# Hybrid transformer block: two gated FFNs, linear recurrence, windowed attention

A Trainium2 kernel in Tile, and a series of changes to it. Each change is traced through the code, then its result is given.

The kernel streams every weight in `worder` through three raw buffers, splits each into a high and a low F32R part, and forms each full product as three matmuls into PSUM banks. Feature-major activations live in the single-slot tags `uh` and `ul`, and the larger intermediates share fifteen slots of the tag `b8`. Epilogues, recurrence chunks and attention blocks are generators: `start` runs one to its first `yield`, and each `tick()` counts every live one down and resumes it at zero. Semaphores are derived from the order in which the code reads and writes tiles, so a read written before its producer is not held back for it.

## The inputs

The reference program's inputs, by name, type and shape:

~~~text
x: float32 [1, 512, 1024]
ffn1_pre_g: float32 [1, 1024]
ffn1_w_gu: float32 [1, 1024, 5632]
ffn1_w_down: float32 [1, 2816, 1024]
ffn1_post_g: float32 [1, 1024]
mix_pre_g: float32 [1, 1024]
w_in: float32 [1, 1024, 5632]
conv_w: float32 [1, 4, 1024]
conv_b: float32 [1, 1024]
lru_w_a: float32 [1, 16, 64, 64]
lru_b_a: float32 [1, 1024]
lru_w_x: float32 [1, 16, 64, 64]
lru_b_x: float32 [1, 1024]
lru_lambda: float32 [1, 1024]
attn_sinks: float32 [1, 16]
w_proj_lru: float32 [1, 1024, 1024]
w_proj_attn: float32 [1, 1024, 1024]
w_out: float32 [1, 1024, 1024]
mix_post_g: float32 [1, 1024]
ffn2_pre_g: float32 [1, 1024]
ffn2_w_gu: float32 [1, 1024, 5632]
ffn2_w_down: float32 [1, 2816, 1024]
ffn2_post_g: float32 [1, 1024]
~~~

## The kernel

This version passes the check below.

~~~python
from contextlib import ExitStack
import concourse.bass as bass
import concourse.tile as tile
from concourse import mybir
from concourse.masks import make_identity
from concourse._compat import with_exitstack
F32 = mybir.dt.float32
F32R = mybir.dt.float32r
AF = mybir.ActivationFunctionType
ALU = mybir.AluOpType
AX = mybir.AxisListType
PSUM = bass.MemoryType.PSUM
DRAM = bass.MemoryType.DRAM
P = 128
Y0, Y1 = 2, 1
T = 512
NT = T // P
D = 1024
KD = D // P
FF = 2816
KF = FF // P
EPS = 1e-6
NH = 16
NKV = 4
HD = 64
SQRT_2_PI = 0.7978845608028654
GELU_C = 0.044715
@with_exitstack
def hybrid_block_kernel(ctx, tc, x, gains, gu1, dn1, w_x, w_gate, w_qkv, w_gl, w_ga, w_pl, w_pa,
                        w_o, gu2, dn2, vecs, bd, sinks, rope, mask, out):
    nc = tc.nc
    V, A, G, PE, SP = nc.vector, nc.scalar, nc.gpsimd, nc.tensor, nc.sync
    const = ctx.enter_context(tc.tile_pool(name="const", bufs=1))
    upool = ctx.enter_context(tc.tile_pool(name="upool", bufs=1))
    big = ctx.enter_context(tc.tile_pool(name="big", bufs=15))
    rawp = ctx.enter_context(tc.tile_pool(name="rawp", bufs=3))
    t4p = ctx.enter_context(tc.tile_pool(name="t4p", bufs=5))
    t2p = ctx.enter_context(tc.tile_pool(name="t2p", bufs=10))
    small = ctx.enter_context(tc.tile_pool(name="small", bufs=8))
    psum = ctx.enter_context(tc.tile_pool(name="psum", bufs=8, space=PSUM))
    dram = ctx.enter_context(tc.tile_pool(name="dram", bufs=1, space=DRAM))
    def bank(name):
        return psum.tile([P, 512], F32, name=name, tag="bank")
    def t4(name, dtype=F32):
        return t4p.tile([P, 1024], dtype, name=name, tag="t4")
    def t2(name, dtype=F32):
        return t2p.tile([P, 512], dtype, name=name, tag="t2")
    def b8(name, shape, dtype=F32):
        return big.tile(shape, dtype, name=name, tag="b8")
    def sm(name, n=1):
        return small.tile([P, n], F32, name=name, tag=f"sm{n}")
    worder = []
    for gu, dn in ((gu1, dn1), (gu2, dn2)):
        worder += [gu[j, i] for j in range(KF) for i in range(2)]
        worder += [dn[c] for c in range(KF)]
        if gu is gu1:
            worder += [w_x[c] for c in range(4)] + [w_qkv[0, i] for i in range(4)]
            worder += [w_x[c] for c in range(4, 8)] + [w_qkv[1, i] for i in range(4)]
            worder += [w_gate[c] for c in range(8)] + [w_qkv[2, i] for i in range(4)]
            worder += [w[c] for c in range(8) for w in (w_gl, w_pl)]
            worder += [w[c] for c in range(8) for w in (w_ga, w_pa)]
            worder += [w_o[c] for c in range(8)]
    AHEAD = 2
    RAHEAD = 3
    raws = []
    wready = []
    wdma = []
    wpos = [0]
    def wload(upto):
        while len(raws) < min(upto, len(worder)):
            n = len(raws)
            raw = rawp.tile([P, 1024], F32, name=f"wraw{n}", tag="wraw")
            wdma.append(SP.dma_start(raw, worder[n]))
            raws.append(raw)
    def wsplit(upto):
        while len(wready) < min(upto, len(worder)):
            n = len(wready)
            w = b8(f"w{n}", [P, 2, 1024], F32R)
            A.copy(w[:, 0, :], raws[n])
            V.tensor_tensor(out=w[:, 1, :], in0=raws[n], in1=w[:, 0, :].bitcast(F32), op=ALU.subtract)
            wready.append((w[:, 0, :], w[:, 1, :]))
            wload(n + 1 + RAHEAD)
    def wget():
        i = wpos[0]
        wpos[0] += 1
        wsplit(i + 1 + AHEAD)
        return wready[i]
    live = []
    def start(gen):
        n = next(gen, None)
        if n is not None:
            live.append([gen, n])
    def tick():
        for item in list(live):
            item[1] -= 1
            if item[1] <= 0:
                n = next(item[0], None)
                if n is None:
                    live.remove(item)
                else:
                    item[1] = n
    def mm3(o, ah, al, bh, bl, start, stop):
        PE.matmul(o, lhsT=ah, rhs=bh, start=start, stop=False)
        PE.matmul(o, lhsT=ah, rhs=bl, start=False, stop=False)
        PE.matmul(o, lhsT=al, rhs=bh, start=False, stop=stop)
    def gain_pair(i, n, name):
        t = b8(name, [P, 2, D])
        for j in range(n):
            (SP if name == "g_pre1" else A).dma_start(t[:, j, :], gains[i + j].partition_broadcast(P))
        return t[:, 0, :], t[:, 1, :]
    xv = x.rearrange("(t p) d -> t p d", p=P)
    ov = out.rearrange("(t p) d -> t p d", p=P)
    xin = []
    for t in range(NT):
        xt = b8(f"x_{t}", [P, 2, D])
        SP.dma_start(xt[:, 0, :], xv[t])
        xin.append(xt)
        if t == 0:
            g_pre = gain_pair(0, 1, "g_pre1")[0]
        if t >= 1:
            wload(t)
    ident = const.tile([P, P], F32, name="ident")
    make_identity(nc, ident)
    mhalf = const.tile([P, 1], F32, name="mhalf")
    G.memset(mhalf, -0.5)
    def rstd(ms, name):
        r = sm(name)
        G.tensor_tensor(out=r, in0=ms, in1=mhalf, op=ALU.pow)
        return r
    def new_u(name):
        uh = upool.tile([P, KD, T], F32R, name=f"{name}h", tag="uh")
        ul = upool.tile([P, KD, T], F32R, name=f"{name}l", tag="ul")
        return uh, ul
    def normalise(h, un, t, g, name):
        ms = sm(f"{name}ms{t}")
        A.activation(un, h, AF.Square, scale=1.0 / 32.0, accum_out=ms)
        me = sm(f"{name}me{t}")
        V.tensor_scalar_add(me, ms, EPS)
        r = rstd(me, f"{name}r{t}")
        V.scalar_tensor_tensor(out=un, in0=h, scalar=r, in1=g, op0=ALU.mult, op1=ALU.mult)
        return un
    def to_features(un, t, u, name):
        uh, ul = u
        for half in range(2):
            b = bank(f"{name}tp{t}{half}")
            for i in range(4):
                k = 4 * half + i
                PE.transpose(out=b[:, i * P:(i + 1) * P], in_=un[:, k * P:(k + 1) * P], identity=ident)
            bv = b.rearrange("p (k t) -> p k t", k=4)
            sl = (slice(None), slice(4 * half, 4 * half + 4), slice(t * P, (t + 1) * P))
            A.copy(uh[sl], bv)
            V.tensor_tensor(out=ul[sl], in0=bv, in1=uh[sl].bitcast(F32), op=ALU.subtract)
    def post_norm(banks, t, g, rh, scale, name, dst=None):
        ms2 = sm(f"{name}ps{t}", 2)
        res, h = rh[:, 0, :], rh[:, 1, :]
        for i in range(2):
            A.activation(h[:, i * 512:(i + 1) * 512], banks[i], AF.Square, scale=1.0 / 32.0,
                         accum_out=ms2[:, i:i + 1])
        me = sm(f"{name}pe{t}")
        V.tensor_scalar(out=me, in0=ms2[:, 0:1], scalar1=ms2[:, 1:2], scalar2=EPS, op0=ALU.add, op1=ALU.add)
        r = rstd(me, f"{name}pr{t}")
        for i in range(2):
            sl = slice(i * 512, (i + 1) * 512)
            V.scalar_tensor_tensor(out=h[:, sl], in0=banks[i], scalar=r, in1=g[:, sl], op0=ALU.mult, op1=ALU.mult)
            if dst is not None:
                V.scalar_tensor_tensor(out=h[:, sl], in0=h[:, sl], scalar=scale, in1=res[:, sl],
                                       op0=ALU.mult, op1=ALU.add)
                (SP if i == 0 else A).dma_start(dst[:, sl], h[:, sl])
        if dst is None:
            V.scalar_tensor_tensor(out=h, in0=h, scalar=scale, in1=res, op0=ALU.mult, op1=ALU.add)
        return h
    def feat_chunk(b, w, u, tok):
        wh, wl = w
        for k in range(KD):
            ks = slice(k * P, (k + 1) * P)
            mm3(b[:, tok], wh[:, ks], wl[:, ks], u[0][:, k, tok], u[1][:, k, tok], k == 0, k == KD - 1)
    ALL = slice(0, T)
    HALVES = (slice(0, T // 2), slice(T // 2, T))
    def first_four(u, name, done):
        first = []
        for i in range(4):
            first.append((wget(), bank(f"{name}{i}")))
        for tok in HALVES:
            for i, (w, b) in enumerate(first):
                feat_chunk(b, w, u, tok)
                tick()
                if tok is HALVES[1]:
                    done(i, b)
    def split_chunk(p, ph, pl, i):
        A.copy(ph[:, i, :], p[:, i, :])
        V.tensor_tensor(out=pl[:, i, :], in0=p[:, i, :], in1=ph[:, i, :].bitcast(F32), op=ALU.subtract)
    def gate_up(u, name):
        ps = []
        sp = []
        def split(c):
            if c % 4 == 0:
                sp.append((b8(f"{name}ph{c // 4}", [P, 4, T], F32R), b8(f"{name}pl{c // 4}", [P, 4, T], F32R)))
            split_chunk(ps[c // 4], *sp[-1], c % 4)
        def chunk(c):
            if c + 2 < KF and c >= 2:
                split(c + 2)
            return sp[c // 4]
        def tail(j, bg, bu):
            if j % 4 == 0:
                ps.append(b8(f"{name}p{j // 4}", [P, 4, T]))
            s = t2(f"{name}s{j}")
            A.activation(s, bg, AF.Tanh, scale=0.5)
            V.scalar_tensor_tensor(out=s, in0=s, scalar=1.0, in1=bg, op0=ALU.add, op1=ALU.mult)
            V.scalar_tensor_tensor(out=ps[-1][:, j % 4, :], in0=s, scalar=0.5, in1=bu, op0=ALU.mult, op1=ALU.mult)
        bs = []
        def done(i, b):
            bs.append(b)
            if i % 2 == 1:
                tail(i // 2, bs[i - 1], b)
        first_four(u, f"{name}f", done)
        for j in range(2, KF):
            bb = []
            for i in range(2):
                w = wget()
                b = bank(f"{name}g{j}{i}")
                feat_chunk(b, w, u, ALL)
                tick()
                bb.append(b)
            tail(j, *bb)
            if j >= KF - 4:
                split(j - KF + 4)
        return chunk
    def token_out(chunk, n, epilogue, name, TAIL=5):
        banks = {}
        def block(t, c, w, half):
            ph, pl = chunks[c]
            ts_ = slice(t * P, (t + 1) * P)
            if (t, half) not in banks:
                banks[t, half] = bank(f"{name}o{t}{half}")
            ns = slice(half * 512, (half + 1) * 512)
            mm3(banks[t, half], ph[:, c % 4, ts_], pl[:, c % 4, ts_], w[0][:, ns], w[1][:, ns], c == 0, c == n - 1)
        chunks = {}
        tail = []
        for c in range(n):
            w = wget()
            chunks[c] = chunk(c)
            if c < n - TAIL:
                for t in range(NT):
                    for half in range(2):
                        block(t, c, w, half)
                tick()
            else:
                tail.append((c, w))
        for t in range(NT):
            for half in range(2):
                for c, w in tail:
                    block(t, c, w, half)
            start(epilogue(t, (banks[t, 0], banks[t, 1])))
            tick()
    def boundary(src, dst, g_post, g_pre, u, scale, name):
        rhs = []
        def residual():
            t = len(rhs)
            if t < NT:
                rh = b8(f"{name}rh{t}", [P, 2, D])
                A.dma_start(rh[:, 0, :], src[t])
                rhs.append(rh)
        residual()
        residual()
        def epilogue(t, banks):
            residual()
            h = post_norm(banks, t, g_post, rhs[t], scale, f"{name}q", dst[t] if g_pre is None else None)
            if g_pre is None:
                return
            un = normalise(h, t4(f"{name}un{t}"), t, g_pre, f"{name}n")
            A.dma_start(dst[t], h)
            yield 3
            to_features(un, t, u, f"{name}n")
        return epilogue
    u1 = new_u("u1")
    def first_norm(t):
        un = normalise(xin[t][:, 0, :], xin[t][:, 1, :], t, g_pre, "n1")
        if t >= 2:
            yield t - 1
        to_features(un, t, u1, "n1")
    for t in range(NT):
        start(first_norm(t))
        if t < 2:
            wsplit(t + 1)
    chunk1 = gate_up(u1, "f1")
    g_post, g_pre = gain_pair(1, 2, "g_b1")
    u2 = new_u("u2")
    hs = [dram.tile([P, D], F32, name=f"h_spill{t}") for t in range(NT)]
    token_out(chunk1, KF, boundary(xv, hs, g_post, g_pre, u2, 0.5, "b1"), "f1")
    vec = const.tile([P, 8, KD], F32, name="vec")
    sink = const.tile([P, NH], F32, name="sink")
    cs = const.tile([P, 2, NT, HD // 2], F32, name="cs")
    msk = const.tile([P, 2 * P], F32, name="msk")
    with tc.issue_after(wdma[2 * KF].ins):
        SP.dma_start(vec, vecs)
        SP.dma_start(sink, sinks.partition_broadcast(P))
        SP.dma_start(cs, rope)
        SP.dma_start(msk, mask)
    hb = const.tile([P, 2, KD], F32, name="hb")
    V.tensor_scalar_mul(hb, vec[:, 5:7, :], 0.5)
    lam = vec[:, 7, :]
    sp = const.tile([P, KD], F32, name="sp")
    z = const.tile([P, KD], F32, name="z")
    q2 = const.tile([P, KD], F32, name="q2")
    A.activation(z, lam, AF.Abs)
    A.activation(z, z, AF.Exp, scale=-1.0)
    V.tensor_scalar_add(q2, z, 2.0)
    V.reciprocal(q2, q2)
    V.tensor_tensor(out=z, in0=z, in1=q2, op=ALU.mult)
    V.tensor_tensor(out=q2, in0=z, in1=z, op=ALU.mult)
    V.tensor_scalar_mul(sp, q2, 1.0 / 17.0)
    for d in range(15, 1, -2):
        V.scalar_tensor_tensor(out=sp, in0=sp, scalar=1.0 / d, in1=q2, op0=ALU.add, op1=ALU.mult)
    V.scalar_tensor_tensor(out=sp, in0=sp, scalar=1.0, in1=z, op0=ALU.add, op1=ALU.mult)
    V.tensor_scalar(out=z, in0=lam, scalar1=-1.0, scalar2=0.0, op0=ALU.mult, op1=ALU.max)
    V.scalar_tensor_tensor(out=sp, in0=sp, scalar=2.0, in1=z, op0=ALU.mult, op1=ALU.add)
    nsp = const.tile([P, KD], F32, name="nsp")
    V.tensor_scalar_mul(nsp, sp, -4.0)
    bdt = []
    for i in range(2):
        raw = t4(f"bdraw{i}")
        A.dma_start(raw, bd[i])
        t = b8(f"bd{i}", [P, 2, D], F32R)
        A.copy(t[:, 0, :], raw)
        V.tensor_tensor(out=t[:, 1, :], in0=raw, in1=t[:, 0, :].bitcast(F32), op=ALU.subtract)
        bdt.append(t)
    def lru_chunk(c, b, a4, m4, bx4, last):
        i = c % 4
        xc = t2(f"xc{c}")
        A.activation(xc, b, AF.Identity, scale=vec[:, 3, c:c + 1], bias=vec[:, 4, c:c + 1])
        for s in range(1, 4):
            V.scalar_tensor_tensor(out=xc[:, s:], in0=b[:, :T - s], scalar=vec[:, 3 - s, c:c + 1], in1=xc[:, s:],
                                   op0=ALU.mult, op1=ALU.add)
        xh, xl = t2(f"xch{c}", F32R), t2(f"xcl{c}", F32R)
        A.copy(xh, xc)
        V.tensor_tensor(out=xl, in0=xc, in1=xh.bitcast(F32), op=ALU.subtract)
        yield Y1 if c >= 4 else Y0
        cb = slice(c * P, (c + 1) * P)
        br, bi = bank(f"r{c}"), bank(f"i{c}")
        mm3(br, bdt[0][:, 0, cb], bdt[0][:, 1, cb], xh, xl, True, True)
        mm3(bi, bdt[1][:, 0, cb], bdt[1][:, 1, cb], xh, xl, True, True)
        tr = t2(f"tr{c}")
        A.activation(tr, br, AF.Tanh, scale=0.5, bias=hb[:, 0, c:c + 1])
        ti = bx4[:, i, :]
        A.activation(ti, bi, AF.Tanh, scale=0.5, bias=hb[:, 1, c:c + 1])
        V.scalar_tensor_tensor(out=ti, in0=ti, scalar=1.0, in1=xc, op0=ALU.add, op1=ALU.mult)
        A.activation(a4[:, i, :], tr, AF.Exp, scale=nsp[:, c:c + 1], bias=nsp[:, c:c + 1])
        A.activation(tr, tr, AF.Tanh, scale=nsp[:, c:c + 1], bias=nsp[:, c:c + 1])
        A.activation(m4[:, i, :], a4[:, i, :], AF.Square)
        V.scalar_tensor_tensor(out=m4[:, i, :], in0=m4[:, i, :], scalar=1.0, in1=tr, op0=ALU.add, op1=ALU.mult)
        if not last:
            return
        yield 1
        V.tensor_scalar_min(m4, m4, 0.0)
        A.activation(m4, m4, AF.Sqrt, scale=-0.25)
        for i in range(4):
            yield 1
            V.tensor_tensor(out=bx4[:, i, :], in0=bx4[:, i, :], in1=m4[:, i, :], op=ALU.mult)
            V.tensor_tensor_scan(out=m4[:, i, :], data0=a4[:, i, :], data1=bx4[:, i, :], initial=0.0,
                                 op0=ALU.mult, op1=ALU.add)
    hl = []
    def x_group(gi):
        a4, m4, bx4 = (b8(f"{n}{gi}", [P, 4, T]) for n in ("la", "lm", "lb"))
        hl.append(m4)
        cr = range(4 * gi, 4 * gi + 4)
        if gi == 0:
            first_four(u2, "x", lambda c, b: start(lru_chunk(c, b, a4, m4, bx4, c == cr[-1])))
        else:
            for c in cr:
                w = wget()
                b = bank(f"x{c}")
                feat_chunk(b, w, u2, ALL)
                tick()
                start(lru_chunk(c, b, a4, m4, bx4, c == cr[-1]))
    def qkv_group(gi, unit=lambda i: None):
        bs = [bank(f"qkv{gi}_{t}") for t in range(NT)]
        for kk in range(4):
            wh, wl = wget()
            for t in range(NT):
                for k2 in range(2):
                    k = 2 * kk + k2
                    ns = slice(k2 * 512, (k2 + 1) * 512)
                    ts_ = slice(t * P, (t + 1) * P)
                    mm3(bs[t], u2[0][:, k, ts_], u2[1][:, k, ts_], wh[:, ns], wl[:, ns], k == 0, k == KD - 1)
            tick()
            unit(kk)
        return bs
    def rotate(b, n, t, name):
        zv = b[:, :n * HD].rearrange("p (h e) -> p h e", e=HD // 2)
        sh = [P, 2 * n, HD // 2]
        za, zb = t2(f"{name}a"), t2(f"{name}b")
        av = za[:, :n * HD].rearrange("p (h e) -> p h e", e=HD // 2)
        bv = zb[:, :n * HD].rearrange("p (h e) -> p h e", e=HD // 2)
        V.tensor_tensor(out=av, in0=zv, in1=cs[:, 0, t:t + 1, :].broadcast_to(sh), op=ALU.mult)
        V.tensor_tensor(out=bv, in0=zv, in1=cs[:, 1, t:t + 1, :].broadcast_to(sh), op=ALU.mult)
        a5 = av.rearrange("p (h two) e -> p h two e", two=2)
        b5 = bv.rearrange("p (h two) e -> p h two e", two=2)
        G.tensor_tensor(out=a5[:, :, 0, :], in0=a5[:, :, 0, :], in1=b5[:, :, 1, :], op=ALU.subtract)
        G.tensor_tensor(out=a5[:, :, 1, :], in0=a5[:, :, 1, :], in1=b5[:, :, 0, :], op=ALU.add)
        return za[:, :n * HD].rearrange("p (h e) -> p h e", e=HD)
    def kv_tile(b, t, kp, vt):
        ko = rotate(b, NKV, t, f"ko{t}")
        ks = t4(f"ks{t}", F32R).rearrange("p (s g u e) -> p s g u e", s=2, g=NKV, u=2)
        kb = ko.rearrange("p g (u e) -> p g u e", u=1).broadcast_to([P, NKV, 2, HD])
        A.copy(ks[:, 0], kb)
        V.tensor_tensor(out=ks[:, 1], in0=kb, in1=ks[:, 0].bitcast(F32), op=ALU.subtract)
        vv = b[:, NKV * HD:].rearrange("p (g e) -> p g e", e=HD)
        A.copy(vt[:, t, :, 0, :], vv)
        V.tensor_tensor(out=vt[:, t, :, 1, :], in0=vv, in1=vt[:, t, :, 0, :].bitcast(F32), op=ALU.subtract)
        yield 1 + t
        for s in range(2):
            b = bank(f"kt{t}{s}")
            for g in range(NKV):
                PE.transpose(out=b[:, g * P:(g + 1) * P],
                             in_=ks[:, s, g].rearrange("p u e -> p (u e)").bitcast(F32), identity=ident)
            for i in range(2):
                bv = b[:, 2 * i * P:(2 * i + 2) * P].rearrange("p (g k) -> p g k", g=2)
                if s == 0:
                    A.copy(kp[i][:, s, t], bv)
                else:
                    V.tensor_copy(kp[i][:, s, t], bv)
    def q_tile(b, t, gi, qt):
        qo = rotate(b, 8, t, f"qo{gi}{t}")
        qs = t4(f"qs{gi}{t}", F32R).rearrange("p (h s e) -> p h s e", h=8, s=2)
        A.copy(qs[:, :, 0, :], qo)
        V.tensor_tensor(out=qs[:, :, 1, :], in0=qo, in1=qs[:, :, 0, :].bitcast(F32), op=ALU.subtract)
        yield 1 + t
        for half in range(2):
            b = bank(f"qtp{gi}{t}{half}")
            for i in range(4):
                PE.transpose(out=b[:, i * P:(i + 1) * P],
                             in_=qs[:, 4 * half + i].rearrange("p s e -> p (s e)").bitcast(F32), identity=ident)
            bv = b.rearrange("p (h k) -> p h k", h=4)
            dst = qt[t // 2][:, t % 2, 4 * half:4 * half + 4, :]
            if half == 0:
                A.copy(dst, bv)
            else:
                V.tensor_copy(dst, bv)
    def attend(g, n, qt, kp, vt, y):
        nm = f"at{g}{n}"
        nk = 1 if n == 0 else 2
        W = nk * P
        tiles = slice(n - nk + 1, n + 1)
        s = t4(f"{nm}s")[:, :4 * W].rearrange("p (h w) -> p h w", h=4)
        mk = msk[:, 2 * P - W:].rearrange("p (o w) -> p o w", o=1).broadcast_to([P, 2, W])
        for half in range(2):
            b = bank(f"{nm}b{half}")
            for i in range(2):
                q = qt[n // 2][:, n % 2, (g % 2) * 4 + 2 * half + i, :]
                o = b[:, i * W:(i + 1) * W].rearrange("p (a k) -> p a k", a=nk)
                for sgn in range(2):
                    PE.matmul(o, lhsT=q, rhs=kp[g // 2][:, sgn, tiles, g % 2, :], start=sgn == 0, stop=sgn == 1)
            V.scalar_tensor_tensor(out=s[:, 2 * half:2 * half + 2, :],
                                   in0=b[:, :2 * W].rearrange("p (h w) -> p h w", h=2), scalar=HD ** -0.5, in1=mk,
                                   op0=ALU.mult, op1=ALU.add)
        sk = sink[:, 4 * g:4 * g + 4]
        mx = sm(f"{nm}m", 4)
        V.reduce_max(mx, s, axis=AX.X)
        V.tensor_tensor(out=mx, in0=mx, in1=sk, op=ALU.max)
        es = sm(f"{nm}e", 4)
        V.tensor_tensor(out=es, in0=sk, in1=mx, op=ALU.subtract)
        V.tensor_scalar_mul(mx, mx, -1.0)
        ss = sm(f"{nm}ss", 4)
        for j in range(4):
            A.activation(s[:, j, :], s[:, j, :], AF.Exp, bias=mx[:, j:j + 1], accum_out=ss[:, j:j + 1])
        A.activation(es, es, AF.Exp)
        V.tensor_tensor(out=ss, in0=ss, in1=es, op=ALU.add)
        V.reciprocal(ss, ss)
        G.tensor_tensor(out=s, in0=s, in1=ss.rearrange("p (h o) -> p h o", o=1).broadcast_to([P, 4, W]), op=ALU.mult)
        yield 2
        pt = []
        for kb in range(nk):
            b = bank(f"{nm}t{kb}")
            for j in range(4):
                PE.transpose(out=b[:, j * P:(j + 1) * P], in_=s[:, j, kb * P:(kb + 1) * P], identity=ident)
            ph, pl = t2(f"{nm}ph{kb}", F32R), t2(f"{nm}pl{kb}", F32R)
            A.copy(ph, b)
            V.tensor_tensor(out=pl, in0=b, in1=ph.bitcast(F32), op=ALU.subtract)
            pt.append((ph, pl))
        yield 1
        o = bank(f"{nm}o")
        for kb in range(nk):
            v = vt[:, n - nk + 1 + kb, g].rearrange("p s e -> p (s e)")
            for i in range(2):
                PE.matmul(o, lhsT=v, rhs=pt[kb][i], start=kb + i == 0, stop=kb + i == nk)
        r = g % 2
        own, oth = slice(HD * r, HD * r + HD), slice(HD * (1 - r), HD * (1 - r) + HD)
        tmp = t2(f"{nm}c")
        A.copy(tmp[own, :], o[oth, :])
        V.tensor_tensor(out=y[own, :, n * P:(n + 1) * P], in0=o[own, :].rearrange("p (h q) -> p h q", h=4),
                        in1=tmp[own, :].rearrange("p (h q) -> p h q", h=4), op=ALU.add)
    yl = []
    def gate_chunk(c):
        w = wget()
        b = bank(f"gt{c}")
        feat_chunk(b, w, u2, ALL)
        if c % 4 == 0:
            yl.append((b8(f"ylh{c}", [P, 4, T], F32R), b8(f"yll{c}", [P, 4, T], F32R)))
        p = t2(f"gp{c}")
        A.activation(p, b, AF.Square)
        V.scalar_tensor_tensor(out=p, in0=p, scalar=1.0 / GELU_C, in1=b, op0=ALU.add, op1=ALU.mult)
        A.activation(p, p, AF.Tanh, scale=SQRT_2_PI * GELU_C)
        V.scalar_tensor_tensor(out=p, in0=p, scalar=1.0, in1=b, op0=ALU.add, op1=ALU.mult)
        V.scalar_tensor_tensor(out=p, in0=p, scalar=0.5, in1=hl[c // 4][:, c % 4, :], op0=ALU.mult, op1=ALU.mult)
        yh, yo = yl[-1]
        A.copy(yh[:, c % 4, :], p)
        V.tensor_tensor(out=yo[:, c % 4, :], in0=p, in1=yh[:, c % 4, :].bitcast(F32), op=ALU.subtract)
        tick()
    def sig_gate(c, src, name):
        w = wget()
        b = bank(f"{name}g{c}")
        feat_chunk(b, w, u2, ALL)
        s = t2(f"{name}s{c}")
        A.activation(s, b, AF.Tanh, scale=0.5)
        tick()
        wh, wl = wget()
        b = bank(f"{name}p{c}")
        for k in range(KD):
            ks = slice(k * P, (k + 1) * P)
            sh, sl = src[k // 4]
            mm3(b, wh[:, ks], wl[:, ks], sh[:, k % 4, :], sl[:, k % 4, :], k == 0, k == KD - 1)
        tick()
        return s, b
    x_group(0)
    bs = qkv_group(0)
    kp = [b8(f"kp{i}", [P, 2, NT, 2, P], F32R) for i in range(2)]
    vt = b8("vt", [P, NT, NKV, 2, HD], F32R)
    for t in range(NT):
        start(kv_tile(bs[t], t, kp, vt))
    x_group(1)
    def q_group(gi, unit=lambda i: None):
        bs = qkv_group(1 + gi, unit)
        qt = [b8(f"qt{gi}{i}", [P, 2, 8, P], F32R) for i in range(2)]
        for t in range(NT):
            start(q_tile(bs[t], t, gi, qt))
        return qt
    q0 = q_group(0)
    y0 = b8("ya0", [P, 4, T])
    todo = [(g, n) for n in range(NT) for g in range(2)]
    def next_attend(*a):
        if todo:
            g, n = todo.pop(0)
            start(attend(g, n, q0 if g < 2 else q1, kp, vt, y0 if g < 2 else y1))
    for c in range(KD):
        gate_chunk(c)
        if c >= 1:
            next_attend()
    q1 = q_group(1, next_attend)
    y1 = b8("ya1", [P, 4, T])
    ya = []
    def split_y(src, name):
        d = b8(f"{name}h", [P, 4, T], F32R), b8(f"{name}l", [P, 4, T], F32R)
        ya.append(d)
        for i in range(4):
            split_chunk(src, *d, i)
            yield 1
    m1 = []
    todo += [(g, n) for n in range(NT) for g in range(2, 4)]
    for c in range(KD):
        s, b = sig_gate(c, yl, "gl")
        if c % 4 == 0:
            m1.append(b8(f"m1{c}", [P, 4, T]))
        V.scalar_tensor_tensor(out=m1[-1][:, c % 4, :], in0=s, scalar=1.0, in1=b, op0=ALU.add, op1=ALU.mult)
        if c == 0:
            start(split_y(y0, "ya0"))
        next_attend()
        if c % 2 == 1:
            next_attend()
    while live:
        tick()
    start(split_y(y1, "ya1"))
    while live:
        tick()
    mg = []
    for c in range(KD):
        s, b = sig_gate(c, ya, "ga")
        if c % 4 == 0:
            mg.append((b8(f"mgh{c}", [P, 4, T], F32R), b8(f"mgl{c}", [P, 4, T], F32R)))
        V.scalar_tensor_tensor(out=s, in0=s, scalar=1.0, in1=b, op0=ALU.add, op1=ALU.mult)
        V.tensor_tensor(out=s, in0=s, in1=m1[c // 4][:, c % 4, :], op=ALU.add)
        mh, ml = mg[-1]
        A.mul(mh[:, c % 4, :], s, 0.5)
        V.scalar_tensor_tensor(out=ml[:, c % 4, :], in0=s, scalar=0.5, in1=mh[:, c % 4, :].bitcast(F32),
                               op0=ALU.mult, op1=ALU.subtract)
    g_post, g_pre = gain_pair(3, 2, "g_b2")
    u3 = new_u("u3")
    hs2 = [dram.tile([P, D], F32, name=f"h2_spill{t}") for t in range(NT)]
    token_out(lambda c: mg[c // 4], KD, boundary(hs, hs2, g_post, g_pre, u3, 1.0, "b2"), "wo")
    chunk2 = gate_up(u3, "f2")
    g_post, _ = gain_pair(5, 1, "g_b3")
    token_out(chunk2, KF, boundary(hs2, ov, g_post, None, None, 0.5, "b3"), "f2")
_VECS = ["conv_b", "lru_b_a", "lru_b_x", "lru_lambda"]
def _layout(inputs):
    import numpy as np
    c = np.ascontiguousarray
    f = {k: np.asarray(v)[0] for k, v in inputs.items()}
    a = {}
    a["x"] = c(f["x"])
    a["gains"] = np.stack([f[n] for n in ("ffn1_pre_g", "ffn1_post_g", "mix_pre_g", "mix_post_g",
                                          "ffn2_pre_g", "ffn2_post_g")])
    def gu(w):
        return c(w.reshape(KD, P, 2, KF, P).transpose(3, 2, 1, 0, 4).reshape(KF, 2, P, D))
    def chunks(w):
        return c(w.reshape(KD, P, KD, P).transpose(2, 1, 0, 3).reshape(KD, P, D))
    a["gu1"], a["dn1"] = gu(f["ffn1_w_gu"]), c(f["ffn1_w_down"].reshape(KF, P, D))
    w = f["w_in"]
    a["w_x"], a["w_gate"] = chunks(w[:, D:2 * D]), chunks(w[:, :D])
    qkv = np.stack([w[:, 3072:3584], w[:, 2048:2560], w[:, 2560:3072]])
    a["w_qkv"] = c(qkv.reshape(3, 4, 2, P, 512).transpose(0, 1, 3, 2, 4).reshape(3, 4, P, 1024))
    a["w_gl"], a["w_ga"] = chunks(w[:, 3584:4608]), chunks(w[:, 4608:])
    a["w_pl"] = chunks(f["w_proj_lru"])
    wa = f["w_proj_attn"].reshape(2, 2, 4, HD, D).transpose(0, 2, 1, 3, 4).reshape(D, D)
    a["w_pa"] = chunks(wa)
    a["w_o"] = c(f["w_out"].reshape(KD, P, D))
    a["gu2"], a["dn2"] = gu(f["ffn2_w_gu"]), c(f["ffn2_w_down"].reshape(KF, P, D))
    vec = [f["conv_w"][i] for i in range(4)] + [f[n] for n in _VECS]
    a["vecs"] = c(np.stack(vec).reshape(8, KD, P).transpose(2, 0, 1))
    bd = np.zeros((2, 2, HD, KD, 2, HD), np.float32)
    wb = np.stack([f["lru_w_a"], f["lru_w_x"]]).reshape(2, KD, 2, HD, HD)
    for r in range(2):
        bd[:, r, :, :, r, :] = wb[:, :, r].transpose(0, 2, 1, 3)
    a["bd"] = bd.reshape(2, P, D)
    a["sinks"] = f["attn_sinks"]
    half = HD // 2
    inv = (10000.0 ** (-np.arange(half) / half)).astype(np.float32)
    ang = np.arange(T, dtype=np.float32)[:, None] * inv[None, :]
    a["rope"] = c(np.stack([np.cos(ang), np.sin(ang)]).astype(np.float32).reshape(2, NT, P, half).transpose(2, 0, 1, 3))
    qi, si = np.arange(P)[:, None], np.arange(2 * P)[None, :]
    a["mask"] = np.where((si > qi) & (si <= qi + P), 0.0, -1e30).astype(np.float32)
    return a
_OUTS = [((1, 512, 1024), "float32")]
def kernel(**inputs):
    import numpy as _np
    import concourse.bacc as _bacc
    import concourse.tile as _tile
    from concourse import mybir as _mybir
    from concourse.bass_utils import run_bass_kernel_spmd as _run
    nc = _bacc.Bacc("TRN2", target_bir_lowering=False, num_devices=1)
    arrays, args = {}, []
    for name, a in _layout(inputs).items():
        arrays[f"in_{name}_dram"] = a
        args.append(nc.dram_tensor(f"in_{name}_dram", a.shape, _mybir.dt.from_np(a.dtype), kind="ExternalInput").ap())
    shape, dtype = _OUTS[0]
    o = nc.dram_tensor("out_0_dram", shape, _mybir.dt.from_np(_np.dtype(dtype)), kind="ExternalOutput").ap()
    args.append(o[0])
    with _tile.TileContext(nc) as tc:
        hybrid_block_kernel(tc, *args)
    r = _run(nc, [arrays], core_ids=[0])
    return r.results[0]["out_0_dram"]
~~~

## The check

Each version is built for the chip and then run in the instruction-level simulator with its race detector on. The run must end, and the outputs must be finite and agree with the reference within bounds. A version can fail by a data race (a PSUM bank conflict among them), a semaphore race, a deadlock, NaN or inf, wrong values, a read of memory that it has not written, or a refusal by the build. The simulator fills memory that was never written with NaN and refuses most reads of bytes that still belong to an earlier tile. Tile gives a tile its slot at its first write; tiles of one tag take their slots in the order in which the code first writes them, while other ready work may be reordered; a deadlock over slots is found when the kernel is built.

## Change 1, to the kernel above

~~~diff
--- before.py
+++ after.py
@@ -77,7 +77,8 @@
             n = len(wready)
             w = b8(f"w{n}", [P, 2, 1024], F32R)
             A.copy(w[:, 0, :], raws[n])
-            V.tensor_tensor(out=w[:, 1, :], in0=raws[n], in1=w[:, 0, :].bitcast(F32), op=ALU.subtract)
+            V.tensor_tensor(out=w[:, 1, :], in0=raws[n], in1=w[:, 0, :].bitcast(F32),
+                            op=ALU.subtract)
             wready.append((w[:, 0, :], w[:, 1, :]))
             wload(n + 1 + RAHEAD)
     def wget():
@@ -153,9 +154,12 @@
     def post_norm(banks, t, g, rh, scale, name, dst=None):
         ms2 = sm(f"{name}ps{t}", 2)
         res, h = rh[:, 0, :], rh[:, 1, :]
+        junk = t4(f"{name}sq{t}")
+        cols = (slice(0, 512), slice(512, 1024))
         for i in range(2):
-            A.activation(h[:, i * 512:(i + 1) * 512], banks[i], AF.Square, scale=1.0 / 32.0,
-                         accum_out=ms2[:, i:i + 1])
+            A.activation(junk[:, cols[i]], banks[i], AF.Square, scale=1.0 / 32.0, accum_out=ms2[:, i:i + 1])
+            V.scalar_tensor_tensor(out=h[:, cols[i]], in0=banks[i], scalar=scale, in1=g[:, cols[i]],
+                                   op0=ALU.mult, op1=ALU.mult)
         me = sm(f"{name}pe{t}")
         V.tensor_scalar(out=me, in0=ms2[:, 0:1], scalar1=ms2[:, 1:2], scalar2=EPS, op0=ALU.add, op1=ALU.add)
         r = rstd(me, f"{name}pr{t}")
~~~

The change sends the Square output of `post_norm` to a new `t4` tile `junk`, adds a write of `h` from `banks[i]`, `scale` and `g` inside that loop, and rewraps one line. Two things are to be checked: whether the later writes of `h` leave `r` and `scale` applied exactly once each, and whether the five `t4` slots serve `junk`, `un` and `bdraw` without a circular wait.

The added instruction stores `banks[i]` times `scale` times `g` in `h[:, cols[i]]`, and no line reads that value. After `r = rstd(me, f"{name}pr{t}")` the second loop writes the same two column ranges from `in0=banks[i], scalar=r, in1=g[:, sl]`, and the write-after-write dependence keeps this one last. One further instruction applies `scalar=scale` and adds `res`, per half when `dst` is given and over all of `h` otherwise. `ms2` still receives the sums of squares of `banks[i]`. Each factor therefore enters once.

First writes of the tag run `junk`, `un` for `t` = 0 to 3, then two `bdraw`, around the first boundary; the second boundary has no `bdraw` after it, and the third writes `junk` alone. A `junk` is never read, so it is dead after its two Squares. With `yield 3` and one `tick()` per tail iteration, `to_features` for tile 0 is issued at `t` = 2 and for tile 1 at `t` = 3. The tiles held are `un0`, `un1` and either `junk2` or `un2`; then `un1`, `un2` and either `junk3` or `un3`; then `un2`, `un3` and both `bdraw`. Four of five slots suffice, so no tile waits for a release coded after it.

Verdict: it passes the check.

Result: the version passed the check.

## Change 2, on top of change 1

~~~diff
--- before.py
+++ after.py
@@ -13,6 +13,10 @@
 DRAM = bass.MemoryType.DRAM
 P = 128
 Y0, Y1 = 2, 1
+W0, W1 = 3, 2
+TA = (5, 5, 5)
+TF = 4
+AT0, AT1 = (2, 3, 4, 5, 6, 7), (0, 1)
 T = 512
 NT = T // P
 D = 1024
@@ -77,8 +81,7 @@
             n = len(wready)
             w = b8(f"w{n}", [P, 2, 1024], F32R)
             A.copy(w[:, 0, :], raws[n])
-            V.tensor_tensor(out=w[:, 1, :], in0=raws[n], in1=w[:, 0, :].bitcast(F32),
-                            op=ALU.subtract)
+            V.tensor_tensor(out=w[:, 1, :], in0=raws[n], in1=w[:, 0, :].bitcast(F32), op=ALU.subtract)
             wready.append((w[:, 0, :], w[:, 1, :]))
             wload(n + 1 + RAHEAD)
     def wget():
@@ -229,7 +232,7 @@
             if j >= KF - 4:
                 split(j - KF + 4)
         return chunk
-    def token_out(chunk, n, epilogue, name, TAIL=5):
+    def token_out(chunk, n, epilogue, name, TAIL):
         banks = {}
         def block(t, c, w, half):
             ph, pl = chunks[c]
@@ -273,7 +276,7 @@
                 return
             un = normalise(h, t4(f"{name}un{t}"), t, g_pre, f"{name}n")
             A.dma_start(dst[t], h)
-            yield 3
+            yield TF
             to_features(un, t, u, f"{name}n")
         return epilogue
     u1 = new_u("u1")
@@ -290,7 +293,7 @@
     g_post, g_pre = gain_pair(1, 2, "g_b1")
     u2 = new_u("u2")
     hs = [dram.tile([P, D], F32, name=f"h_spill{t}") for t in range(NT)]
-    token_out(chunk1, KF, boundary(xv, hs, g_post, g_pre, u2, 0.5, "b1"), "f1")
+    token_out(chunk1, KF, boundary(xv, hs, g_post, g_pre, u2, 0.5, "b1"), "f1", TA[0])
     vec = const.tile([P, 8, KD], F32, name="vec")
     sink = const.tile([P, NH], F32, name="sink")
     cs = const.tile([P, 2, NT, HD // 2], F32, name="cs")
@@ -471,7 +474,7 @@
         V.tensor_tensor(out=ss, in0=ss, in1=es, op=ALU.add)
         V.reciprocal(ss, ss)
         G.tensor_tensor(out=s, in0=s, in1=ss.rearrange("p (h o) -> p h o", o=1).broadcast_to([P, 4, W]), op=ALU.mult)
-        yield 2
+        yield W0
         pt = []
         for kb in range(nk):
             b = bank(f"{nm}t{kb}")
@@ -481,7 +484,7 @@
             A.copy(ph, b)
             V.tensor_tensor(out=pl, in0=b, in1=ph.bitcast(F32), op=ALU.subtract)
             pt.append((ph, pl))
-        yield 1
+        yield W1
         o = bank(f"{nm}o")
         for kb in range(nk):
             v = vt[:, n - nk + 1 + kb, g].rearrange("p s e -> p (s e)")
@@ -547,9 +550,9 @@
             start(attend(g, n, q0 if g < 2 else q1, kp, vt, y0 if g < 2 else y1))
     for c in range(KD):
         gate_chunk(c)
-        if c >= 1:
+        if c in AT0:
             next_attend()
-    q1 = q_group(1, next_attend)
+    q1 = q_group(1, lambda i: next_attend() if i in AT1 else None)
     y1 = b8("ya1", [P, 4, T])
     ya = []
     def split_y(src, name):
@@ -565,7 +568,7 @@
         if c % 4 == 0:
             m1.append(b8(f"m1{c}", [P, 4, T]))
         V.scalar_tensor_tensor(out=m1[-1][:, c % 4, :], in0=s, scalar=1.0, in1=b, op0=ALU.add, op1=ALU.mult)
-        if c == 0:
+        if c == 2:
             start(split_y(y0, "ya0"))
         next_attend()
         if c % 2 == 1:
@@ -589,10 +592,10 @@
     g_post, g_pre = gain_pair(3, 2, "g_b2")
     u3 = new_u("u3")
     hs2 = [dram.tile([P, D], F32, name=f"h2_spill{t}") for t in range(NT)]
-    token_out(lambda c: mg[c // 4], KD, boundary(hs, hs2, g_post, g_pre, u3, 1.0, "b2"), "wo")
+    token_out(lambda c: mg[c // 4], KD, boundary(hs, hs2, g_post, g_pre, u3, 1.0, "b2"), "wo", TA[1])
     chunk2 = gate_up(u3, "f2")
     g_post, _ = gain_pair(5, 1, "g_b3")
-    token_out(chunk2, KF, boundary(hs2, ov, g_post, None, None, 0.5, "b3"), "f2")
+    token_out(chunk2, KF, boundary(hs2, ov, g_post, None, None, 0.5, "b3"), "f2", TA[2])
 _VECS = ["conv_b", "lru_b_a", "lru_b_x", "lru_lambda"]
 def _layout(inputs):
     import numpy as np
~~~

The change turns delays and tail lengths into constants, lengthens the waits in `attend` and before `to_features`, respaces the attention starts and starts `split_y(y0)` at `c == 2`. Two things are to be checked: whether the five `t4` slots cover `junk`, the waiting `un` tiles and `bdraw`, and whether `to_features` has written every token tile of `u2` and `u3` that each `first_four` half reads.

First writes of the tag run `junk`, `un` for `t` = 0 to 3, then two `bdraw`, around the first boundary. With `TF = 4` and one `tick()` per tail iteration, the tile 0 epilogue resumes in the tick of `t` = 3, after `un3` is written. A `junk` is dead after its Squares, so up to that tick the peak is `un0`, `un1`, `un2` and either `junk3` or `un3`: four. After that tick `un1` to `un3` and both `bdraw` make five. The slots suffice.

When `token_out` ends, tile 0 of `u2` is written and the counters of tiles 1, 2 and 3 stand at 1, 2 and 3. No `tick()` follows before `first_four(u2, "x", ...)` issues its first `feat_chunk`, with `HALVES[0]`, tokens 0 to 255. Its first matmul takes `u[0][:, k, tok]`, the tile `u2h`, while tokens 128 to 255 await the tick after that chunk.

Tag `uh` has one slot, so those bytes still belong to `u1h`, and the read is refused. `u3` has the same gap in `gate_up`, reached later. A chip would multiply stale features.

Verdict: it reads memory that it has not written, or goes out of bounds.

Result: the version read memory that it had not written, or went out of bounds.

~~~text
RuntimeError: Attempt to read data for sbuf tensor u2h_1723 (id: 153) accessed memory that's potentially conflicting with
  - u1h_104 (line 135, id: 16)
~~~

## Change 3, to the kernel above

~~~diff
--- before.py
+++ after.py
@@ -13,6 +13,7 @@
 DRAM = bass.MemoryType.DRAM
 P = 128
 Y0, Y1 = 2, 1
+AT0, AT1 = (2, 4,  6, 7), (0,1,2,3)
 T = 512
 NT = T // P
 D = 1024
@@ -543,9 +544,9 @@
             start(attend(g, n, q0 if g < 2 else q1, kp, vt, y0 if g < 2 else y1))
     for c in range(KD):
         gate_chunk(c)
-        if c >= 1:
+        if c in AT0:
             next_attend()
-    q1 = q_group(1, next_attend)
+    q1 = q_group(1, lambda i: next_attend() if i in AT1 else None)
     y1 = b8("ya1", [P, 4, T])
     ya = []
     def split_y(src, name):
~~~

The change starts the first eight `attend` generators after gate chunks 2, 4, 6 and 7 and after all four units of `q_group(1)`. Two things are to be checked: whether every `attend` that writes `y0` has issued its last write before `split_y(y0)` reads it, and whether the five `t4` slots serve the waiting `s` tiles and the four new `qs` tiles without deadlock.

The eight entries of `todo` go out after gate chunks 2, 4, 6, 7 and after `kk` = 0, 1, 2, 3. In `qkv_group`, `tick()` precedes `unit(kk)`, so the last one, `(g, n)` = (1, 3), starts after the final tick of `q_group(1)`. It needs two ticks for `yield 2` and one for `yield 1` before it writes `y[own, :, n * P:(n + 1) * P]`. `sig_gate(0)` ticks twice: the first leaves its count at 1, the second only builds `pt`. Then `if c == 0:` starts `split_y`, whose first `split_chunk` copies `y0[:, 0, :]` whole. Partitions 64 to 127, tokens 384 to 511 of `y0` (tile `ya0`) are unwritten and still belong to an earlier `b8` tile, so the read is refused. The write comes in `sig_gate(1)`, and a chip would split stale bytes.

At the `q_tile` starts, the `s` tiles of (0, 3) and (1, 3) wait, and four `qs` make six tiles for five slots. The fourth `qs` waits for the transposes of an `s` or of the first `qs`. Those do not read it, so no circle closes.

Verdict: it reads memory that it has not written, or goes out of bounds.

Result: the version read memory that it had not written, or went out of bounds.

~~~text
RuntimeError: Attempt to read data for sbuf tensor ya0_3542 (id: 353) accessed memory that's potentially conflicting with
  - lm0_2576 (line 50, id: 255)
~~~

## Change 4, to the kernel above

~~~diff
--- before.py
+++ after.py
@@ -13,6 +13,7 @@
 DRAM = bass.MemoryType.DRAM
 P = 128
 Y0, Y1 = 2, 1
+AT0, AT1 = (1, 3, 5, 7), (0,1,2,3)
 T = 512
 NT = T // P
 D = 1024
@@ -543,9 +544,9 @@
             start(attend(g, n, q0 if g < 2 else q1, kp, vt, y0 if g < 2 else y1))
     for c in range(KD):
         gate_chunk(c)
-        if c >= 1:
+        if c in AT0:
             next_attend()
-    q1 = q_group(1, next_attend)
+    q1 = q_group(1, lambda i: next_attend() if i in AT1 else None)
     y1 = b8("ya1", [P, 4, T])
     ya = []
     def split_y(src, name):
~~~

The change starts the first eight `attend` generators after gate chunks 1, 3, 5 and 7 and after each of the four units of `q_group(1)`. Two things are to be checked: whether the `t4` slots held by unfinished `attend` tiles can be freed for the `qs` tiles of `q_group(1)`, and whether all of `y0` is written before the `split_y` started at `c == 0` reads it.

With `yield 2`, an `s` tile is held until the second tick after its start. The blocks started at `kk` = 0 and 1 are transposed in the ticks of `kk` = 2 and 3, so when the four `q_tile` generators start, only the `s` tiles of (0, 3) and (1, 3) are held. Four `qs` bring the demand to six against five slots. The fourth `qs` needs one release: the `s` of (0, 3) and the first `qs` are both read by transposes coded in the first tick of `sig_gate(0)`. Those transposes do not use the fourth `qs`, so the slots can be freed.

Block (1, 3) starts from `unit(3)`, after the last tick of `qkv_group`. Its write to `y` falls on its third tick, while `sig_gate(0)` contains two. `start(split_y(y0, "ya0"))` at `c == 0` therefore comes before that write, and `split_chunk` reads all of `y0[:, 0, :]`. In `ya0`, partitions 64 to 127 at tokens 384 to 511 have no writer yet and still belong to the slot's earlier `b8` tile. The read is refused; a chip would carry leftover bytes into `ya`.

Verdict: it reads memory that it has not written, or goes out of bounds.

Result: the version read memory that it had not written, or went out of bounds.

~~~text
RuntimeError: Attempt to read data for sbuf tensor ya0_3542 (id: 353) accessed memory that's potentially conflicting with
  - w85_3597 (line 50, id: 359)
~~~

## Change 5, to the kernel above

~~~diff
--- before.py
+++ after.py
@@ -13,6 +13,7 @@
 DRAM = bass.MemoryType.DRAM
 P = 128
 Y0, Y1 = 2, 1
+AT0, AT1 = (0,2,4,6), (0,1,2,3)
 T = 512
 NT = T // P
 D = 1024
@@ -543,9 +544,9 @@
             start(attend(g, n, q0 if g < 2 else q1, kp, vt, y0 if g < 2 else y1))
     for c in range(KD):
         gate_chunk(c)
-        if c >= 1:
+        if c in AT0:
             next_attend()
-    q1 = q_group(1, next_attend)
+    q1 = q_group(1, lambda i: next_attend() if i in AT1 else None)
     y1 = b8("ya1", [P, 4, T])
     ya = []
     def split_y(src, name):
~~~

The change starts the first eight `attend` generators after gate chunks 0, 2, 4 and 6 and after each of the four units of `q_group(1)`. Two things are to be checked: whether `q_tile` has written the part of `q0` that the `attend` started at chunk 0 reads, and whether the last `attend` on `y0` completes its write before `split_y(y0)` reads that region.

`q_group(0)` starts `q_tile` for `t` = 0 to 3 with `yield 1 + t`. The `tick()` that ends `gate_chunk(0)` resumes `t` = 0, which fills `qt[0][:, 0]` for all eight heads. `next_attend()` comes after that call, and block (0, 0) reads `qt[n // 2][:, n % 2, ...]` with `n` = 0, the part just written. Block (0, 1) starts after chunk 4, and token tile 1 was filled in the tick of chunk 1. The first place holds.

Chunks 0, 2, 4 and 6 start four blocks, and `kk` = 0 to 3 start the other four. `unit(kk)` stands after `tick()`, so block (1, 3) sees no tick inside `q_group(1)`. Its delays of 2 and 1 put its write to `y0` on the third later tick; `sig_gate(0)` supplies two. `split_y(y0, "ya0")` starts at `c == 0` and its first `split_chunk` reads `y0[:, 0, :]`, including partitions 64 to 127 at tokens 384 to 511, which only block (1, 3) writes. Those bytes of `ya0` still belong to the slot's previous `b8` tile, so the read is refused. A chip would split stale values.

Verdict: it reads memory that it has not written, or goes out of bounds.

Result: the version read memory that it had not written, or went out of bounds.

~~~text
RuntimeError: Attempt to read data for sbuf tensor ya0_3542 (id: 353) accessed memory that's potentially conflicting with
  - la1_3093 (line 50, id: 304)
~~~

## Change 6, to the kernel above

~~~diff
--- before.py
+++ after.py
@@ -13,6 +13,10 @@
 DRAM = bass.MemoryType.DRAM
 P = 128
 Y0, Y1 = 2, 1
+W0, W1 = 3, 2
+TA = (5, 5, 5)
+TF = 4
+AT0, AT1 = (2, 3, 4, 5, 6, 7), (0, 1)
 T = 512
 NT = T // P
 D = 1024
@@ -77,7 +81,8 @@
             n = len(wready)
             w = b8(f"w{n}", [P, 2, 1024], F32R)
             A.copy(w[:, 0, :], raws[n])
-            V.tensor_tensor(out=w[:, 1, :], in0=raws[n], in1=w[:, 0, :].bitcast(F32), op=ALU.subtract)
+            V.tensor_tensor(out=w[:, 1, :], in0=raws[n], in1=w[:, 0, :].bitcast(F32),
+                                               op=ALU.subtract)
             wready.append((w[:, 0, :], w[:, 1, :]))
             wload(n + 1 + RAHEAD)
     def wget():
@@ -225,7 +230,7 @@
             if j >= KF - 4:
                 split(j - KF + 4)
         return chunk
-    def token_out(chunk, n, epilogue, name, TAIL=5):
+    def token_out(chunk, n, epilogue, name, TAIL):
         banks = {}
         def block(t, c, w, half):
             ph, pl = chunks[c]
@@ -269,7 +274,7 @@
                 return
             un = normalise(h, t4(f"{name}un{t}"), t, g_pre, f"{name}n")
             A.dma_start(dst[t], h)
-            yield 3
+            yield TF
             to_features(un, t, u, f"{name}n")
         return epilogue
     u1 = new_u("u1")
@@ -286,7 +291,7 @@
     g_post, g_pre = gain_pair(1, 2, "g_b1")
     u2 = new_u("u2")
     hs = [dram.tile([P, D], F32, name=f"h_spill{t}") for t in range(NT)]
-    token_out(chunk1, KF, boundary(xv, hs, g_post, g_pre, u2, 0.5, "b1"), "f1")
+    token_out(chunk1, KF, boundary(xv, hs, g_post, g_pre, u2, 0.5, "b1"), "f1", TA[0])
     vec = const.tile([P, 8, KD], F32, name="vec")
     sink = const.tile([P, NH], F32, name="sink")
     cs = const.tile([P, 2, NT, HD // 2], F32, name="cs")
@@ -467,7 +472,7 @@
         V.tensor_tensor(out=ss, in0=ss, in1=es, op=ALU.add)
         V.reciprocal(ss, ss)
         G.tensor_tensor(out=s, in0=s, in1=ss.rearrange("p (h o) -> p h o", o=1).broadcast_to([P, 4, W]), op=ALU.mult)
-        yield 2
+        yield W0
         pt = []
         for kb in range(nk):
             b = bank(f"{nm}t{kb}")
@@ -477,7 +482,7 @@
             A.copy(ph, b)
             V.tensor_tensor(out=pl, in0=b, in1=ph.bitcast(F32), op=ALU.subtract)
             pt.append((ph, pl))
-        yield 1
+        yield W1
         o = bank(f"{nm}o")
         for kb in range(nk):
             v = vt[:, n - nk + 1 + kb, g].rearrange("p s e -> p (s e)")
@@ -543,9 +548,9 @@
             start(attend(g, n, q0 if g < 2 else q1, kp, vt, y0 if g < 2 else y1))
     for c in range(KD):
         gate_chunk(c)
-        if c >= 1:
+        if c in AT0:
             next_attend()
-    q1 = q_group(1, next_attend)
+    q1 = q_group(1, lambda i: next_attend() if i in AT1 else None)
     y1 = b8("ya1", [P, 4, T])
     ya = []
     def split_y(src, name):
@@ -561,7 +566,7 @@
         if c % 4 == 0:
             m1.append(b8(f"m1{c}", [P, 4, T]))
         V.scalar_tensor_tensor(out=m1[-1][:, c % 4, :], in0=s, scalar=1.0, in1=b, op0=ALU.add, op1=ALU.mult)
-        if c == 0:
+        if c == 2:
             start(split_y(y0, "ya0"))
         next_attend()
         if c % 2 == 1:
@@ -585,10 +590,10 @@
     g_post, g_pre = gain_pair(3, 2, "g_b2")
     u3 = new_u("u3")
     hs2 = [dram.tile([P, D], F32, name=f"h2_spill{t}") for t in range(NT)]
-    token_out(lambda c: mg[c // 4], KD, boundary(hs, hs2, g_post, g_pre, u3, 1.0, "b2"), "wo")
+    token_out(lambda c: mg[c // 4], KD, boundary(hs, hs2, g_post, g_pre, u3, 1.0, "b2"), "wo", TA[1])
     chunk2 = gate_up(u3, "f2")
     g_post, _ = gain_pair(5, 1, "g_b3")
-    token_out(chunk2, KF, boundary(hs2, ov, g_post, None, None, 0.5, "b3"), "f2")
+    token_out(chunk2, KF, boundary(hs2, ov, g_post, None, None, 0.5, "b3"), "f2", TA[2])
 _VECS = ["conv_b", "lru_b_a", "lru_b_x", "lru_lambda"]
 def _layout(inputs):
     import numpy as np
~~~

The change names delays and tail lengths as constants, raises the `attend` yields and the yield before `to_features` by one, respaces attention starts, moves `split_y(y0)` to `c == 2` and rewraps a line. Two things are to be checked: whether `first_four` reads only token tiles of `u2` and `u3` that `to_features` has already written, and whether `y0` is complete when `split_y(y0)` starts.

Each tail iteration of `token_out` starts one epilogue and then ticks once. With `yield TF` at 4, tile 0 gets its fourth tick at `t` = 3, and tiles 1, 2 and 3 leave the loop with 1, 2 and 3 ticks to go. Nothing ticks between there and `first_four(u2, "x", ...)`; its `wget` and `bank` calls do not. The first `feat_chunk` uses `HALVES[0]`, `slice(0, T // 2)`, and its first matmul reads `u[0][:, 0, 0:256]`. Tokens 128 to 255 are tile 1, whose `to_features` is issued only in the tick after this chunk. `u2h` took the one `uh` slot when tile 0 was written, so these columns still belong to `u1h`, and the read is refused. A chip would use stale features. `u3` repeats the gap in the second `gate_up`, later.

For `y0`, the last block starts after `kk` = 1 and needs `W0` + `W1` = 5 ticks. `kk` = 2 and 3 give two, `sig_gate(0)` two, and the first tick of `sig_gate(1)` the fifth. `split_y` at `c == 2` follows, so `y0` is complete there.

Verdict: it reads memory that it has not written, or goes out of bounds.

Result: the version read memory that it had not written, or went out of bounds.

~~~text
RuntimeError: Attempt to read data for sbuf tensor u2h_1723 (id: 153) accessed memory that's potentially conflicting with
  - u1h_104 (line 136, id: 16)
~~~
